# A change to a kernel

A Trainium2 kernel in raw Bass. Each change is traced through the code before it is run; then its result is given, and at the end why.

## The inputs

From the reference program:

~~~python
D_MODEL = 1024
BATCH = 1
SEQ = 256
DEPTH = 2
HEAD_DIM = 64
H_A = 4
H_B = 4
H_C = 8
D_MIX = (H_A + H_B + H_C) * HEAD_DIM
IDX_HEADS = 8
IDX_DIM = 64
TOPK_MAX = 256
DILATIONS = ((128, 1), (512, 4), (2048, 16))
Q_BLOCK = 128
D_FF = 2816
N_MOD = 9
IN_COLS = 3 * D_MIX + IDX_HEADS * IDX_DIM + IDX_DIM + IDX_HEADS
EPS = 1e-6
kernel_name = 'hybrid_dsa_stickbreak_dilated_macaron_adaln'
_drawn_inputs = setup_inputs
def setup_inputs(seed: int = 0) -> dict:
    key = jax.random.key(seed)
    ks = jax.random.split(key, 24)
    f32 = jnp.float32
    L, D = DEPTH, D_MODEL
    def nrm(k, shape, scale):
        return jax.random.normal(k, shape, f32) * scale
    def gain(k, shape):
        return 1.0 + 0.05 * jax.random.normal(k, shape, f32)
    return {
        'x': nrm(ks[0], (BATCH, SEQ, D), 1.0),
        'c': nrm(ks[1], (BATCH, D), 1.0),
        'w_ada': nrm(ks[2], (L, D, N_MOD * D), 0.5 * D ** -0.5),
        'b_ada': nrm(ks[3], (L, N_MOD * D), 0.02),
        'norm_ffn1': gain(ks[4], (L, D)),
        'w_gate1': nrm(ks[5], (L, D, D_FF), D ** -0.5),
        'w_up1': nrm(ks[6], (L, D, D_FF), D ** -0.5),
        'w_down1': nrm(ks[7], (L, D_FF, D), D_FF ** -0.5),
        'norm_mix': gain(ks[8], (L, D)),
        'w_in': nrm(ks[9], (L, D, IN_COLS), D ** -0.5),
        'qn_a': gain(ks[10], (L, HEAD_DIM)),
        'kn_a': gain(ks[11], (L, HEAD_DIM)),
        'qn_c': gain(ks[12], (L, HEAD_DIM)),
        'kn_c': gain(ks[13], (L, HEAD_DIM)),
        'g_out': gain(ks[14], (L, D_MIX)),
        'w_out': nrm(ks[15], (L, D_MIX, D), D_MIX ** -0.5),
        'norm_ffn2': gain(ks[16], (L, D)),
        'w_gate2': nrm(ks[17], (L, D, D_FF), D ** -0.5),
        'w_up2': nrm(ks[18], (L, D, D_FF), D ** -0.5),
        'w_down2': nrm(ks[19], (L, D_FF, D), D_FF ** -0.5),
    }
def setup_inputs(seed=0):
    import zlib
    import numpy as np
    out = dict(_drawn_inputs(seed))
    spreads = {}
    factors = {'norm_ffn1': 3.479,
     'qn_a': 6.543,
     'kn_a': 7.548,
     'qn_c': 5.5,
     'kn_c': 6.939,
     'norm_ffn2': 4.286}
    for name, (base, spread) in spreads.items():
        noise = np.random.default_rng([zlib.crc32(name.encode()), seed]).standard_normal(out[name].shape)
        drawn = base * np.exp(spread * noise) if base else spread * noise
        out[name] = jnp.asarray(drawn.astype(out[name].dtype))
    for name, factor in factors.items():
        out[name] = (out[name] * factor).astype(out[name].dtype)
    return out
~~~

## The kernel

This version passes the check below. Parts that the changes do not touch are left out, as marked.

~~~python
from contextlib import ExitStack
import numpy as np
import concourse.bass as bass
from concourse import mybir
F32 = mybir.dt.float32
F32R = mybir.dt.float32r
BF16 = mybir.dt.bfloat16
I32 = mybir.dt.int32
ALU = mybir.AluOpType
ACT = mybir.ActivationFunctionType
AX_X = mybir.AxisListType.X
P = 128
# ... lines 13 to 18 left out
CW = 256
NSLOT = 3
N_MOD = 9
# ... lines 22 to 26 left out
def build(nc, x, c, w_ada, b_ada, norm_ffn1, w_gate1, w_up1, w_down1, norm_mix, w_in, qn_a, kn_a, qn_c, kn_c,
          g_out, w_out, norm_ffn2, w_gate2, w_up2, w_down2, out):
    _, S, D = x.shape
    L = w_in.shape[0]
    FF = w_gate1.shape[2]
    KT = D // P
    TT = S // P
    NF = FF // CW
    FT = FF // P
    HALF = 512
# ... lines 37 to 42 left out
    NC = len(CHUNKS)
    NORMED = [n for n, (k, _) in enumerate(CHUNKS) if k in ("ka", "qa", "kc", "qc")]
    GAIN = {"qa": 0, "ka": 1, "qc": 2, "kc": 3}
    OUT_CHUNKS = [(0, 1), (1, 1), (2, 1), (3, 1), (4, 2), (6, 2)]
    U_FFN = (0, NF + NC // NSLOT + len(OUT_CHUNKS) // NSLOT)
    U_IN = NF
    U_OUT = NF + NC // NSLOT
    U_LAYER = U_FFN[1] + NF
    ADA_L = N_MOD * D // CW
    AHEAD = 2 * D // CW
# ... lines 53 to 59 stand in the diff
    v_gate2, v_up2, v_down2 = map(wide, (w_gate2, w_up2, w_down2))
    v_in, v_out, v_ada = map(wide, (w_in, w_out, w_ada))
    x_v = x.rearrange("b (t p) d -> p (b t) d", p=P)
    out_v = out.rearrange("b (t p) d -> p (b t) d", p=P)
    ctx = ExitStack()
    with ctx:
        def sb(name, shape, dt=F32):
            return ctx.enter_context(nc.sbuf_tensor(name, shape, dt))
        def sem(name):
            return ctx.enter_context(nc.semaphore(name))
        raws = sb("raw", [P, NSLOT, 8 * CW])
        raw = [raws[:, k, :] for k in range(NSLOT)]
        whi = [sb(f"whi{k}", [P, 8 * CW], F32R) for k in range(NSLOT)]
        wlo = [sb(f"wlo{k}", [P, 8 * CW], F32R) for k in range(NSLOT)]
        ada = sb("ada", [P, 2, KT, CW])
        xs = sb("xs", [P, TT, D])
        xn = sb("xn", [P, TT, D])
        hTf = sb("hTf", [P, KT, S])
        hhi = sb("hhi", [P, KT, S], F32R)
        hlo = sb("hlo", [P, KT, S], F32R)
        gate = sb("gate", [P, D])
# ... lines 81 to 90 left out
        ident = sb("ident", [P, P])
        ones = sb("ones", [P, P])
# ... lines 93 to 99 stand in the diff
        gulo = sb("gulo", [P, 2 * S], F32R)
        top8 = sb("top8", [P, 8])
        cT = sb("cT", [P, KT])
        acc = sb("acc", [P, 2, CW])
        modc = sb("modc", [P, (N_MOD + 2) * KT])
        biasL = sb("biasL", [P, N_MOD, KT])
        cols = sb("cols", [P, L, KT, 13])
        colL = sb("colL", [P, KT, 13])
        qkg = sb("qkg", [P, L, 4])
        qkgL = sb("qkgL", [P, 4])
        modAB = sb("modAB", [P, 2 * KT])
# ... lines 111 to 118 left out
        heads = room[:, 0:16, :]
        vs = room[:, 16:24, :].rearrange("p (t k) s -> p t (k s)", t=TT)
        qk1, qcT, kcT, qbT, kbT = (heads[:, a:b, :] for a, b in ((0, 4), (4, 8), (8, 12), (12, 14), (14, 16)))
        modB, modA = modAB[:, 0:KT], modAB[:, KT:2 * KT]
# ... lines 123 to 130 stand in the diff
        guf = eb[:, 2 * S:4 * S]
        zf = hTf[:, :, :].rearrange("p k s -> p (k s)")
        z0 = zf[:, 0:GRP * S].rearrange("p (h s) -> p h s", h=GRP)
# ... lines 134 to 145 stand in the diff
        maskC = xn[:, 0, 3 * S:4 * S]
        PS = [ctx.enter_context(nc.psum_tensor(f"bank{i}", [P, HALF], F32)) for i in range(8)]
        DB = PS[0:4]
        GB, UB0, UB1, SB_ = PS[4], PS[5], PS[6], PS[7]
        PROJ = [PS[0], PS[1], PS[7]]
        EVEN, ODD, SSB, TRB, PVB = PS[3], PS[4], PS[2], PS[5], PS[6]
        CUM = (PS[2], PS[0], PS[1])
        raw_full = [sem(f"raw_full{k}") for k in range(NSLOT)]
# ... lines 154 to 160 stand in the diff
        modc_read = sem("modc_read")
        gate_done = sem("gate_done")
        gate_read = sem("gate_read")
        bias_full = [sem(f"bias_full{k}") for k in range(2)]
        x_in = sem("x_in")
# ... lines 166 to 169 left out
        tables = sem("tables")
        silu_c = sem("silu_c")
# ... lines 172 to 175 left out
        tp_done = sem("tp_done")
        hTf_ready = sem("hTf_ready")
        mods_ready = sem("mods_ready")
# ... lines 179 to 188 left out
        x_ready = sem("x_ready")
# ... lines 190 to 232 left out
        def at_cols(start, n):
            return slice(start, start + n) if isinstance(start, int) else bass.ds(start, n)
        def turn(l, n):
            return l * U_LAYER + n
        def copied(n):
            return sum(m not in NORMED for m in range(n + 1))
        def nth(l, per_layer, n):
            return l * per_layer + n
        def ada_turn(l, slot, n):
# ... lines 242 to 247 stand in the diff
        NN = 4 * TT
        NORM_AT = {0: 0, 1: 1, 3: 2, 2: 3}
        @block.sync
        def _(sp):
            sp.dma_start(cT[:, :], c.rearrange("b (k p) -> p (b k)", p=P), allow_slow_non_contiguous=True).then_inc(c_in, 16)
# ... lines 253 to 264 stand in the diff
                sp.dma_start(dst, src).then_inc(raw_full[slot], 16)
            def gate_up(use, k0, f0, wg, wu):
# ... lines 267 to 290 stand in the diff
                    if n == QA - 1:
                        for m in (QA - 1, QA):
                            sp.wait_ge(split_done[m % NSLOT], turn(l, U_IN + m // NSLOT) + 1)
                    fill(n % NSLOT, turn(l, U_IN + n // NSLOT), chunk_cols(raw[n % NSLOT], w),
                         v_in[:, bass.ds(k_in, KT), col:col + w], waited=n in (QA - 1, QA))
                for n, (k0, nk) in enumerate(OUT_CHUNKS):
                    fill(n % NSLOT, turn(l, U_OUT + n // NSLOT),
# ... lines 298 to 304 stand in the diff
            sp.wait_ge(x_out, 16 * TT)
        @block.gpsimd
        def _(pool):
            def fill(slot, turn_, row, col):
                pool.wait_ge(ada_used[slot], turn_)
                pool.dma_start(ada[:, slot, :, :], v_ada[:, row, col]).then_inc(ada_full[slot], 16)
# ... lines 311 to 325 stand in the diff
                for n in range(MID):
                    m = AHEAD + 2 * NF + n
# ... lines 328 to 336 stand in the diff
            act.activation(cT[:, :], cT[:, :], ACT.Silu).then_inc(silu_c, 1)
            def split_hi(slot, use, pieces=None):
                act.wait_ge(raw_full[slot], (use + 1) * 16)
                if pieces is None:
                    pieces = [(whi[slot][:, :], raw[slot][:, :])]
                for dst, src in pieces:
                    last = act.activation(dst, src, ACT.Copy)
                last.then_inc(hi_full[slot], 1)
            def root(t, counts):
                act.drain()
                for a, b in ((0, 1),) if len(counts) == 1 else ((0, 2), (2, 3)):
                    act.activation(rs[:, t, a:b], ss[:, t, a:b], ACT.Ln, scale=1.0 / counts[a], bias=eps[:, :])
                act.drain()
                act.activation(rs[:, t, 0:len(counts)], rs[:, t, 0:len(counts)], ACT.Exp, scale=-0.5).then_inc(rs_ready, 1)
            def boundary(l, n, x_done):
                for t in range(TT):
                    act.wait_ge(x_ready, x_done + t + 1)
                    act.activation(xn[:, t, :], xs[:, t, :], ACT.Square, accum_out=ss[:, t, 0:1])
# ... lines 355 to 361 stand in the diff
                for t in range(TT):
                    act.wait_ge(tp_done, nth(l, 4 * 2 * TT, (NORM_AT[n] * TT + t) * 2 + 1))
                    for k in range(4):
                        dst, src = hTf[:, k, t * P:(t + 1) * P], TPB[t][0][:, k * P:(k + 1) * P]
                        if n < 3:
                            act.activation(dst, src, ACT.Identity, scale=modA[:, k:k + 1], bias=modB[:, k:k + 1])
                        else:
                            act.activation(dst, src, ACT.Identity, scale=colL[:, k, 12:13])
                    act.drain()
                    act.wait_ge(hTf_ready, nth(l, NN, NORM_AT[n] * TT + t + 1))
# ... lines 372 to 392 stand in the diff
                pieces = None
                if CHUNKS[n][0] == "ki":
                    r = chunk_cols(raw[slot])
# ... lines 396 to 418 left out
            def inv_rms(l, n):
# ... lines 420 to 424 left out
                act.drain()
# ... lines 426 to 445 left out
            def softplus_log(l, st):
                z, e = ((z0, e0), (z1, e1))[st]
                act.wait_ge(pair_read, nth(l, 8, PAIR_READS.index(f"Z{st}") + 1))
                act.activation(e, z, ACT.Abs)
                act.drain()
                act.activation(e, e, ACT.Exp, scale=-1.0)
                act.drain()
                act.activation(e, e, ACT.Ln, bias=1.0).then_inc(ln_ready, 1)
            def stick_exps(l):
                for j in range(3):
# ... lines 456 to 467 stand in the diff
                for n in range(NC + 1):
                    if n >= 2 and n - 2 in NORMED:
# ... lines 470 to 508 left out
                for n in range(NSLOT, len(OUT_CHUNKS)):
# ... lines 510 to 512 left out
                    split_hi(k, turn(l, U_OUT + 1), [(whi[k][:, 0:nk * D], raw[k][:, 0:nk * D])])
                for k in range(2):
# ... lines 515 to 527 stand in the diff
            dve.memset(eps[:, :], EPS)
            dve.drain()
# ... lines 530 to 533 left out
            dve.tensor_scalar(upper[:, :], upper_i, 0.0, None, ALU.is_ge).then_inc(tables, 1)
# ... lines 535 to 538 left out
            dve.drain()
# ... lines 540 to 543 left out
            dve.drain()
            dve.tensor_tensor(tmpf, tmpf, maskC, ALU.add)
            dve.drain()
            dve.scalar_tensor_tensor(tmpf, distf, float(DILATIONS[0][0]), tmpf, ALU.is_le, ALU.add)
            dve.drain()
            dve.tensor_tensor(tmpf, tmpf, ge0, ALU.mult)
            dve.drain()
            dve.tensor_scalar(maskC, tmpf, 0.0, NEG, ALU.is_equal, ALU.mult)
            for m in (2, 3):
                dve.drain()
                dve.tensor_scalar(ge0, tmpf, float(m), float(np.log(m)), ALU.is_equal, ALU.mult)
                dve.drain()
                dve.tensor_tensor(maskC, maskC, ge0, ALU.add)
            dve.drain()
# ... lines 558 to 560 left out
            for h in range(H_C):
                dve.scalar_tensor_tensor(aliC[:, h, :], distf, -s_c[h], maskC, ALU.mult, ALU.add)
# ... lines 563 to 572 stand in the diff
                        dve.tensor_scalar(sums, chunks[:, :, k, :], cT[:, 0:1], None, ALU.mult)
                    else:
                        last = dve.scalar_tensor_tensor(sums, chunks[:, :, k, :], cT[:, k:k + 1], sums, ALU.mult, ALU.add)
# ... lines 576 to 581 stand in the diff
                weigh_rows(sums, ada[:, slots[0]:slots[-1] + 1, :, :])
                for slot in slots:
                    dve.drain().then_inc(ada_used[slot], 1)
            def weigh_mid(l, m):
                sums = acc[:, m:m + 1, :] if m < 2 else held[:, 0:CW].rearrange("p (a n) -> p a n", a=1)
                weigh_ada([ada_turn(l, m % 2, NF + m // 2 + 1)], [m % 2], sums)
            def read_modc(done, dst, bank):
                dve.wait_ge(modc_done, done)
                return dve.tensor_copy(dst, bank)
            def open_gate(l, n):
                dve.wait_ge(bias_full[GATE_BIAS[n]], 16 * (l + 1 if n == 1 else nth(l, 2, n // 2 + 1)))
# ... lines 593 to 597 left out
            def split_lo(slot, use, pieces=None):
                dve.wait_ge(hi_full[slot], use + 1)
                if pieces is None:
                    pieces = [(wlo[slot][:, :], raw[slot][:, :], whi[slot][:, :])]
                for dst, src, hi in pieces:
                    last = dve.tensor_tensor(dst, src, hi.bitcast(F32), ALU.subtract)
                last.then_inc(split_done[slot], 1)
            def refine(l, n, t, groups, counts):
                dve.wait_ge(rs_ready, nth(l, NN, NORM_AT[n] * TT + t + 1))
                for a, b in ((0, 1),) if groups == 1 else ((0, 2), (2, 3)):
                    dve.tensor_scalar(var[:, t, a:b], ss[:, t, a:b], 1.0 / counts[a], EPS, ALU.mult, ALU.add)
                dve.tensor_tensor(tn[:, t, 0:groups], rs[:, t, 0:groups], rs[:, t, 0:groups], ALU.mult)
                dve.drain()
                dve.tensor_tensor(tn[:, t, 0:groups], tn[:, t, 0:groups], var[:, t, 0:groups], ALU.mult)
                dve.drain()
                dve.tensor_scalar(tn[:, t, 0:groups], tn[:, t, 0:groups], -0.5, 1.5, ALU.mult, ALU.add)
                dve.drain()
                src = xs if n < 3 else xn
                for cut, g in (((0, HALF), 0), ((HALF, D), 0)) if n < 3 else (((0, 256), 0), ((256, 512), 1), ((512, D), 2)):
                    last = dve.tensor_scalar(xn[:, t, cut[0]:cut[1]], src[:, t, cut[0]:cut[1]], rs[:, t, g:g + 1], tn[:, t, g:g + 1], ALU.mult, ALU.mult)
                    if cut[1] in (HALF, D):
                        last.then_inc(xn_ready, 1)
            def transposed(l, n, gain, shift):
                for t in range(TT):
                    dve.wait_ge(tp_done, nth(l, 4 * 2 * TT, (NORM_AT[n] * TT + t) * 2 + 2))
                    bank = TPB[t][1]
                    for k in range(4):
                        last = dve.tensor_scalar(hTf[:, 4 + k, t * P:(t + 1) * P], bank[:, k * P:(k + 1) * P], gain[:, 4 + k:5 + k],
# ... lines 626 to 631 stand in the diff
                    dve.tensor_tensor(hlo[:, :, tok], hTf[:, :, tok], hhi[:, :, tok].bitcast(F32), ALU.subtract).then_inc(h_ready, 1)
            def modulation(l, n, sums):
                dve.drain()
                if n == 1:
                    dve.wait_ge(modc_done, MODC_PRE + nth(l, MODC_L, 1))
# ... lines 637 to 645 stand in the diff
            def residual(l, n):
                if n != 1:
                    open_gate(l, n)
                dve.drain()
                for t in range(TT):
                    dve.wait_ge(d_done, nth(l, NB * TT, n * TT + t + 1))
                    for half in range(2):
                        cut = slice(half * HALF, (half + 1) * HALF)
                        dve.tensor_tensor(xn[:, t, cut], DB[2 * t + half][:, :], gate[:, cut], ALU.mult)
                    dve.drain()
                    if n == 1:
# ... lines 657 to 671 stand in the diff
                    cut = slice(ft * S, (ft + 1) * S)
                    dve.wait_ge(u_done, n * 2 + ft + 1)
                    dve.tensor_tensor(guf[:, cut], silu[:, cut], (UB0, UB1)[ft][:, 0:S], ALU.mult).then_inc(gu_ready, 1)
                    dve.wait_ge(guhi_ready, n * 2 + ft + 1)
# ... lines 676 to 688 stand in the diff
                pieces = None
                if CHUNKS[n][0] == "ki":
                    r, w, v = chunk_cols(raw[slot]), chunk_cols(whi[slot]), chunk_cols(wlo[slot])
# ... lines 692 to 703 left out
            def weigh(l, j):
# ... lines 705 to 709 left out
                for h in range(n_heads):
# ... lines 711 to 718 left out
                    dve.drain()
                if j != 1:
                    dve.scalar_tensor_tensor(sc, sc, HD ** -0.5 * H_I ** -0.5, causal[:, S - w:S], ALU.mult, ALU.add)
                    dve.drain()
            def take_top(t, rounds):
                sc = score[:, t, 0:P * (t + 1)]
                for _ in range(rounds):
                    dve.max(top8[:, :], sc)
                    dve.drain()
                    dve.match_replace(sc, top8[:, :], sc, TAKEN)
                    dve.drain()
            def select(t):
                w = P * (t + 1)
                dve.tensor_scalar(selb[:, t * P:t * P + w], score[:, t, 0:w], TAKEN, NEG, ALU.not_equal, ALU.mult)
                dve.drain()
            def logits(l, job):
# ... lines 735 to 739 left out
                dve.wait_ge(pair_done, nth(l, len(PAIRS), PAIRS.index(job) + 1))
                if j >= 3:
                    dve.wait_ge(tr_done, nth(l, len(TRS), TRS.index((SOFT[j - 3], int(SOFT[j - 3][-1]))) + 1))
# ... lines 743 to 746 left out
                dve.drain()
                if job[0] == "A":
                    t = int(job[-1])
                    dve.tensor_tensor(lg, lg, selb[:, t * P:t * P + w].unsqueeze(1).to_broadcast([P, GRP, w]), ALU.add)
                    dve.drain()
                dve.tensor_reduce(mx[:, j, :], lg, AX_X, ALU.max)
                dve.drain()
                dve.tensor_scalar(mx[:, j, :], mx[:, j, :], -1.0, None, ALU.mult).then_inc(logits_ready, 1)
            def read_out(l, job):
                t = int(job[-1])
                off = {"A": 0, "B": H_A * HD}.get(job[0], (H_A + H_B) * HD + (int(job[1]) * GRP * HD if job[0] == "C" else 0))
                if job[0] != "B":
# ... lines 759 to 761 left out
                    dve.drain()
                dve.wait_ge(pv_done, nth(l, len(PVS), PVS.index(job) + 1))
# ... lines 764 to 767 left out
                else:
                    dve.tensor_tensor(dst.rearrange("p (h d) -> p h d", h=GRP), src.rearrange("p (h d) -> p h d", h=GRP),
                                      rsm[:, j, :].unsqueeze(2).to_broadcast([P, GRP, HD]), ALU.mult).then_inc(o_read, 1)
            def stick_logits(l, st):
                z = (z0, z1)[st]
                w = S - st * P
                dve.wait_ge(pair_done, nth(l, len(PAIRS), PAIRS.index(f"Z{st}") + 1))
# ... lines 775 to 782 left out
            def minus_cum(l):
                for j in range(3):
                    part = z1 if j == 2 else z0[:, 2 * j:2 * j + 2, :]
# ... lines 786 to 807 stand in the diff
                mix_split(l, 1)
                for n in range(NC + 1):
# ... lines 810 to 813 left out
                    if n == 0:
                        open_gate(l, 1)
                        off = 6 * KT
                        read_modc(MODC_PRE + nth(l, MODC_L, 2), modc[:, off:off + 12], PS[1][:, 0:12]).then_inc(modc_read, 1)
# ... lines 818 to 871 left out
                for n in range(NSLOT, len(OUT_CHUNKS)):
                    k = n % NSLOT
                    nk = OUT_CHUNKS[n][1]
                    split_lo(k, turn(l, U_OUT + 1), [(wlo[k][:, 0:nk * D], raw[k][:, 0:nk * D], whi[k][:, 0:nk * D])])
                    if n == NSLOT:
                        weigh_mid(l, 2)
                split_lo(0, turn(l, U_FFN[1]))
                modulation(l, 2, modc[:, 6 * KT:8 * KT])
# ... lines 880 to 887 stand in the diff
            pe.wait_ge(rows_in, 5 * 16)
            for l in range(L):
                for k in range(KT):
                    o = (l * KT + k) * 13
                    last = pe.transpose(PS[0][:, o:o + 13], rows[:, l, k * P:(k + 1) * P], ident[0:13, 0:13])
# ... lines 893 to 897 left out
            def sum_ada(ready, slots, bank, at_=0, sums=acc):
                pe.wait_ge(acc_ready, ready)
                for slot in slots:
                    for j in range(CT):
# ... lines 902 to 914 stand in the diff
                if halves[-1] == 1:
                    last.then_inc(gate_done, 1)
            def turn_h(l, n):
                for t in range(TT):
                    for half in range(2):
                        pe.wait_ge(xn_ready, nth(l, 2 * NN, (NORM_AT[n] * TT + t) * 2 + half + 1))
                        for k in range(4):
                            kk = half * 4 + k
                            last = pe.transpose(TPB[t][half][:, k * P:(k + 1) * P], xn[:, t, kk * P:(kk + 1) * P], ident[:, :])
                        last.then_inc(tp_done, 1)
# ... lines 925 to 928 left out
            def by_high(l, n, ps, wh, wl):
# ... lines 930 to 933 left out
                for k in range(KT):
# ... lines 935 to 942 stand in the diff
                    last = by_high(l, 2 * which, GB[:, ft * S:(ft + 1) * S], wh[:, :, ft * P:(ft + 1) * P], wl[:, :, ft * P:(ft + 1) * P])
                last.then_inc(g_done, 1)
                pe.wait_ge(split_done[1], use + 2)
                wh, wl = chunk_cols(whi[1]), chunk_cols(wlo[1])
                for ft in range(2):
                    for k in range(KT):
                        last = three((UB0, UB1)[ft][:, 0:S], wh[:, k, ft * P:(ft + 1) * P], wl[:, k, ft * P:(ft + 1) * P],
                                     hhi[:, k, :], hlo[:, k, :], k == 0, k == KT - 1)
                    last.then_inc(u_done, 1)
                if is_last:
                    pe.wait_ge(silu_ready, n + 1)
                    spread_gate(l, 2 * which, 0)
                def down(ft, t, close):
                    tok = slice(ft * S + t * P, ft * S + (t + 1) * P)
                    for half in range(2):
                        w = slice(ft * D + half * HALF, ft * D + (half + 1) * HALF)
                        last = three(DB[2 * t + half][:, :], guhi[:, tok], gulo[:, tok], whi[2][:, w], wlo[2][:, w], False, close)
                    return last
                pe.wait_ge(gulo_ready, n * 2 + 1)
                if is_last:
                    spread_gate(l, 2 * which, 1)
                    down(0, 0, False)
                else:
                    for t in range(TT):
                        down(0, t, False)
                pe.wait_ge(split_done[2], use + 2)
                pe.wait_ge(gulo_ready, n * 2 + 2)
                if is_last:
                    down(1, 0, True).then_inc(d_done, 1)
                    down(0, 1, False)
                    down(1, 1, True).then_inc(d_done, 1)
                else:
                    for t in range(TT):
                        down(1, t, False)
            def ffn(l, which):
                for b in range(4):
                    if b == 3:
                        wait_high(l, 2 * which)
                    pe.matmul(DB[b][:, :], zero16[:, :], zero16[:, :].unsqueeze(1).to_broadcast([P, HALF // P, P]), start=True, stop=False)
                with pe.Fori(0, NF - 1) as i:
                    ffn_step(l, which, i, False)
                ffn_step(l, which, NF - 1, True)
            def project(l, n):
# ... lines 986 to 988 left out
                pe.wait_ge(split_done[slot], turn(l, U_IN + n // NSLOT) + 2)
                if n >= 3:
                    if n - 3 in NORMED:
                        pe.wait_ge(proj_dve, nth(l, len(NORMED), NORMED.index(n - 3) + 1))
# ... lines 993 to 1023 left out
            def pair(l, job, products):
# ... lines 1025 to 1027 left out
                elif j >= 1:
                    if PAIRS[j - 1][:3] == "rel":
                        pe.wait_ge(rel_read, nth(l, 3, j))
                    else:
                        pe.wait_ge(pair_read, nth(l, 8, PAIR_READS.index(PAIRS[j - 1]) + 1))
# ... lines 1033 to 1038 left out
            def relevance(l, j):
# ... lines 1040 to 1043 left out
                heads = {0: range(8), 1: range(4), 2: range(4, 8)}[j]
# ... lines 1045 to 1086 left out
            def values(l, job):
# ... lines 1088 to 1093 left out
                else:
                    pe.wait_ge(pT_ready, nth(l, len(TRS), TRS.index((job, t)) + 1))
                    off = 0 if job[0] == "A" else (H_A + H_B) * HD + int(job[1]) * GRP * HD
                    probs = lambda b, h: pT[:, TRS.index((job, b)) % 3, h, :]
                if last_in_bank(PV_BANK, n):
                    pe.wait_ge(o_read, nth(l, len(PVS), last_in_bank(PV_BANK, n)))
                for h in range(GRP):
                    for b in range(t + 1):
# ... lines 1102 to 1124 stand in the diff
                    if n - 1 in NORMED:
                        sum_squares(l, n - 1)
# ... lines 1127 to 1156 left out
                for n, (k0, nk) in enumerate(OUT_CHUNKS):
                    slot = n % NSLOT
                    pe.wait_ge(split_done[slot], turn(l, U_OUT + n // NSLOT) + 2)
# ... lines 1160 to 1182 left out
                            last.then_inc(d_done, 1)
                    if n < len(OUT_CHUNKS) - 1:
# ... lines 1185 to 1191 stand in the diff
    import numpy as _np
    import concourse.bacc as _bacc
# ... lines 1194 to 1206 left out
~~~

## The check

Each version is built for the chip and then run in the instruction-level simulator with its race detector on. The run must end, and the outputs must be finite and agree with the reference within bounds. A version can fail by a data race, a semaphore race, a deadlock, NaN or inf, wrong values, a read of memory that it has not written, or a refusal by the build. The simulator fills memory that was never written with NaN and refuses most reads of bytes that still belong to an earlier tile.

## Change 1, to the kernel above

~~~diff
--- before.py
+++ after.py
@@ -53,7 +53,7 @@
     MID = ADA_L - 3 * NF
     CT = CW // P
     assert MID == 3 and KT * N_MOD == ADA_L * CT
-    ADA_PRE = 2
+    ADA_PRE = 1
     ADA_TURNS = (NF + 2 + NF, NF + 1)
     wide = lambda w: w.rearrange("l (k p) n -> p (l k) n", p=P)
     v_gate, v_up, v_down = map(wide, (w_gate1, w_up1, w_down1))
@@ -93,7 +93,8 @@
         heads1 = sb("heads1", [P, P])
         upper = sb("upper", [P, P])
         zero16 = sb("zero16", [P, P], BF16)
-        LG = [sb(f"LG{k}", [P, 4 * S]) for k in range(2)]
+        LGs = sb("LG", [P, 8 * S])
+        LG = [LGs[:, k * 4 * S:(k + 1) * 4 * S] for k in range(2)]
         pT = sb("pT", [P, 3, GRP, P])
         eb = sb("eb", [P, GRP * (S + P)])
         guhi = sb("guhi", [P, 2 * S], F32R)
@@ -123,8 +124,10 @@
         held = room[:, :, :].rearrange("p k s -> p (k s)")
         GATE_HELD = (0, 3 * D, 0)
         GATE_BIAS = (0, 1, 0)
-        pre_ada = [ada[:, :, :, :]] + [raws[:, 0:2, :].rearrange("p a (k n) -> p a k n", k=KT), heads[:, :, :].rearrange("p (a k) n -> p a k n", a=2)] + [ada[:, :, :, :]]
-        pre_acc = [acc[:, 0:2, :]] + [w.rearrange("p (a n) -> p a n", a=2) for w in (gate[:, 0:HALF], gate[:, HALF:D], eb[:, 0:HALF])]
+        pre_ada = [ada[:, 0:1, :, :], ada[:, 1:2, :, :]] + [heads[:, 8 * k:8 * k + 8, :].unsqueeze(1) for k in range(2)] \
+            + [LGs[:, :].rearrange("p (a k n) -> p a k n", a=1, k=KT), hTf[:, :, :].unsqueeze(1)] + [ada[:, 0:1, :, :], ada[:, 1:2, :, :]]
+        WEIGHED = (1, 3, 5, 7)
+        pre_acc = {1: acc[:, 0:1, :], 3: acc[:, 1:2, :], 5: gate[:, 0:CW].unsqueeze(1), 7: gate[:, CW:2 * CW].unsqueeze(1)}
         rows = vs[0:N_MOD + 4, :, :]
         score = acc
         silu = eb[:, 0:2 * S]
@@ -134,12 +137,8 @@
         z1 = zf[:, GRP * S:GRP * (S + P)].rearrange("p (h s) -> p h s", h=GRP)
         e0 = eb[:, 0:GRP * S].rearrange("p (h s) -> p h s", h=GRP)
         e1 = eb[:, GRP * S:GRP * (S + P)].rearrange("p (h s) -> p h s", h=GRP)
-        disti = hTf[:, 0, :].bitcast(I32)
-        dm4 = hTf[:, 1, :].bitcast(I32)
-        dm16 = hTf[:, 2, :].bitcast(I32)
-        strict_i = hTf[:, 3, :].bitcast(I32)
-        upper_i = hTf[:, 4, 0:P].bitcast(I32)
-        ident_i = hTf[:, 5, 0:P].bitcast(I32)
+        disti, dm4, dm16, strict_i = (eb[:, k * S:(k + 1) * S].bitcast(I32) for k in range(4))
+        upper_i = eb[:, 4 * S:4 * S + P].bitcast(I32)
         distf = xn[:, 0, 0:S]
         ge0 = xn[:, 0, S:2 * S]
         tmpf = xn[:, 0, 2 * S:3 * S]
@@ -154,7 +153,7 @@
         hi_full = [sem(f"hi_full{k}") for k in range(NSLOT)]
         split_done = [sem(f"split_done{k}") for k in range(NSLOT)]
         ada_full = [sem(f"ada_full{k}") for k in range(2)]
-        pre_full = [sem(f"pre_full{k}") for k in range(2)]
+        pre_full = [sem(f"pre_full{m}") for m in range(6)]
         ada_used = [sem(f"ada_used{k}") for k in range(2)]
         acc_ready = sem("acc_ready")
         modc_done = sem("modc_done")
@@ -242,6 +241,7 @@
             return ADA_PRE + l * ADA_TURNS[slot] + n
         MODC_PRE = 1
         MODC_L = 4
+        ACC_PRE = len(WEIGHED)
         ACC_L = NF + MID + NF
         NB = 3
         GROUPS = [H_A * HD, H_B * HD, H_C * HD]
@@ -253,12 +253,11 @@
             sp.dma_start(rows[0:N_MOD, :, :], b_ada.rearrange("l (m d) -> m l d", d=D)).then_inc(rows_in, 16)
             for n, g in enumerate((norm_ffn1, norm_mix, norm_ffn2, g_out)):
                 sp.dma_start(rows[N_MOD + n:N_MOD + n + 1, :, :], g.rearrange("(a l) d -> a l d", a=1)).then_inc(rows_in, 16)
+            sp.dma_start(xs[:, :, :], x_v).then_inc(x_in, 16)
             for n, g in enumerate((qn_a, kn_a, qn_c, kn_c)):
                 for half in range(2):
                     sp.dma_start(qkg[half * HD:half * HD + HD, :, n], g.rearrange("l p -> p l"),
                                  allow_slow_non_contiguous=True).then_inc(gains_in, 16)
-            sp.wait_ge(ada_full[0], 16)
-            sp.dma_start(xs[:, :, :], x_v).then_inc(x_in, 16)
             def fill(slot, use, dst, src, waited=False):
                 if not waited:
                     sp.wait_ge(split_done[slot], use + 1)
@@ -267,24 +266,24 @@
                 fill(0, use, chunk_cols(raw[0]), wg[:, at_cols(k0, KT), at_cols(f0, CW)])
                 fill(1, use, chunk_cols(raw[1]), wu[:, at_cols(k0, KT), at_cols(f0, CW)])
             def down(use, r0, wd):
-                fill(2, use, raw[2][:, :].rearrange("p (k n) -> p k n", k=2), wd[:, bass.ds(r0, 2), :])
+                fill(2, use, raw[2][:, :].rearrange("p (k n) -> p k n", k=2), wd[:, at_cols(r0, 2), :])
             def gate_bias(l, n):
-                sp.dma_start(LG[GATE_BIAS[n]][:, :], b_ada[bass.ds(l, 1), (3 * n + 2) * D:(3 * n + 3) * D]
+                sp.dma_start(LG[GATE_BIAS[n]][:, :], b_ada[l:l + 1, (3 * n + 2) * D:(3 * n + 3) * D]
                              .rearrange("a d -> (a d)").partition_broadcast(P)).then_inc(bias_full[GATE_BIAS[n]], 16)
             def ffn(l, base, wg, wu, wd, *gates):
                 with sp.Fori(0, NF - 1) as i:
-                    use, k0, f0, r0 = (sp.snap(v) for v in (turn(l, base) + i, l * KT, i * CW + CW, l * FT + i * 2))
+                    use, f0, r0 = (sp.snap(v) for v in (i + turn(l, base), i * CW + CW, i * 2 + l * FT))
                     down(use, r0, wd)
-                    gate_up(sp.snap(use + 1), k0, f0, wg, wu)
+                    gate_up(sp.snap(use + 1), l * KT, f0, wg, wu)
                 for n in gates:
                     gate_bias(l, n)
-                down(turn(l, base) + (NF - 1), sp.snap(l * FT + (NF - 1) * 2), wd)
-            sp.wait_ge(acc_ready, 2)
+                down(turn(l, base) + (NF - 1), l * FT + (NF - 1) * 2, wd)
+            sp.wait_ge(ada_full[0], 16)
             gate_up(0, 0, 0, v_gate, v_up)
             QA = CHUNKS.index(("qa", 0))
-            with sp.Fori(0, L) as l:
+            for l in range(L):
                 ffn(l, U_FFN[0], v_gate, v_up, v_down, 0, 1)
-                k_in = sp.snap(l * KT)
+                k_in = l * KT
                 for n, (kind, part) in enumerate(CHUNKS):
                     w = HD + H_I if kind == "ki" else CW
                     col = at[kind] + part * CW
@@ -298,7 +297,8 @@
                          raw[n % NSLOT][:, 0:nk * D].rearrange("p (k n) -> p k n", k=nk), v_out[:, bass.ds(l * KT + k0, nk), :])
                 gate_up(turn(l, U_FFN[1]), k_in, 0, v_gate2, v_up2)
                 ffn(l, U_FFN[1], v_gate2, v_up2, v_down2, 2)
-                gate_up(turn(l, U_LAYER), sp.snap((l + 1) % L * KT), 0, v_gate, v_up)
+                if l + 1 < L:
+                    gate_up(turn(l, U_LAYER), (l + 1) * KT, 0, v_gate, v_up)
             for t in range(TT):
                 sp.wait_ge(x_ready, NB * TT * L + t + 1)
                 sp.dma_start(out_v[:, t, :], xs[:, t, :]).then_inc(x_out, 16)
@@ -311,15 +311,12 @@
             pool.iota(disti, pattern=[[-1, S]], base=P, channel_multiplier=1).then_inc(iotas, 1)
             pool.iota(strict_i, pattern=[[1, S]], base=0, channel_multiplier=-1).then_inc(iotas, 1)
             pool.iota(upper_i, pattern=[[-1, P]], base=0, channel_multiplier=1).then_inc(iotas, 1)
-            for m in range(AHEAD):
-                pair, k = m // 2, m % 2
-                col = slice(m * CW, (m + 1) * CW)
-                if pair in (1, 2):
-                    pool.dma_start(pre_ada[pair][:, k, :, :], v_ada[:, 0:KT, col]).then_inc(pre_full[pair - 1], 16)
-                else:
-                    fill(k, 1 + pair // 3, slice(0, KT), col)
-            with pool.Fori(0, L) as l:
-                rows_l = pool.snap(l * KT)
+            for m in range(6):
+                pool.dma_start(pre_ada[m][:, 0, :, :], v_ada[:, 0:KT, m * CW:(m + 1) * CW]).then_inc(pre_full[m], 16)
+            for k in range(2):
+                fill(k, 1, slice(0, KT), slice((6 + k) * CW, (7 + k) * CW))
+            for l in range(L):
+                rows_l = l * KT
                 with pool.Fori(0, NF) as i:
                     for k in range(2):
                         fill(k, ada_turn(l, k, i + 1), bass.ds(rows_l, KT), bass.ds(i * (2 * CW) + (AHEAD + k) * CW, CW))
@@ -328,9 +325,9 @@
                     fill(n % 2, ada_turn(l, n % 2, NF + n // 2 + 1), bass.ds(rows_l, KT), slice(m * CW, (m + 1) * CW))
                 with pool.Fori(0, NF - AHEAD) as i:
                     fill(0, ada_turn(l, 0, NF + 2 + i + 1), bass.ds(rows_l, KT), bass.ds(i * CW + (ADA_L - (NF - AHEAD)) * CW, CW))
-                rows_n = pool.snap((l + 1) % L * KT)
-                with pool.Fori(0, AHEAD) as i:
-                    fill(0, ada_turn(l, 0, NF + 2 + NF - AHEAD + i + 1), bass.ds(rows_n, KT), bass.ds(i * CW, CW))
+                if l + 1 < L:
+                    with pool.Fori(0, AHEAD) as i:
+                        fill(0, ada_turn(l, 0, NF + 2 + NF - AHEAD + i + 1), bass.ds(rows_l + KT, KT), bass.ds(i * CW, CW))
         @block.scalar
         def _(act):
             act.wait_ge(c_in, 16)
@@ -355,7 +352,11 @@
                     root(t, [D])
                 if n in (0, 2):
                     act.preload_act_table(ACT.Silu)
+                if l == 0 and n == 0:
+                    split_hi(0, 0)
                 high_of_h(l, n)
+                if l == 0 and n == 0:
+                    split_hi(1, 0)
             def high_of_h(l, n):
                 if n < 3:
                     act.wait_ge(mods_ready, nth(l, NB, n + 1))
@@ -372,21 +373,19 @@
                     act.activation(hhi[:, :, t * P:(t + 1) * P], hTf[:, :, t * P:(t + 1) * P], ACT.Copy).then_inc(hhi_ready, 1)
             def ffn_step(l, which, i, ahead, after):
                 base = turn(l, U_FFN[which])
-                n = nth(l, 2 * NF, which * NF) + i
+                n = i + nth(l, 2 * NF, which * NF)
                 act.wait_ge(g_done, n + 1)
                 act.activation(silu, GB[:, :], ACT.Silu).then_inc(silu_ready, 1)
-                split_hi(2, base + i)
+                split_hi(2, i + base)
                 for ft in range(2):
                     act.wait_ge(gu_ready, n * 2 + ft + 1)
                     act.activation(guhi[:, ft * S:(ft + 1) * S], guf[:, ft * S:(ft + 1) * S], ACT.Copy).then_inc(guhi_ready, 1)
-                    if ft == 0 or ahead:
-                        split_hi(ft, after + i if ahead else after)
-                if not ahead:
-                    split_hi(1, after)
+                    if after is not None:
+                        split_hi(ft, i + after if ahead else after)
             def ffn(l, which, after):
                 with act.Fori(0, NF - 1) as i:
                     ffn_step(l, which, i, True, turn(l, U_FFN[which] + 1))
-                ffn_step(l, which, NF - 1, False, turn(l, after))
+                ffn_step(l, which, NF - 1, False, after and turn(l, after))
                 act.preload_act_table_set("natural_log_exp_and_others")
             def mix_split(l, n):
                 slot = n % NSLOT
@@ -456,12 +455,9 @@
                     act.wait_ge(zc_ready, nth(l, 3, j + 1))
                     part = z1 if j == 2 else z0[:, 2 * j:2 * j + 2, :]
                     act.activation(part, part, ACT.Exp).then_inc(a_ready, 1)
-            act.wait_ge(tables, 2)
-            act.wait_ge(x_in, 16)
+            act.wait_ge(tables, 1)
             act.preload_act_table_set("natural_log_exp_and_others")
-            for k in range(2):
-                split_hi(k, 0)
-            with act.Fori(0, L) as l:
+            for l in range(L):
                 boundary(l, 0, nth(l, NB * TT, 0))
                 ffn(l, 0, U_IN)
                 boundary(l, 1, nth(l, NB * TT, TT))
@@ -515,13 +511,11 @@
                     act.wait_ge(out_done, nth(l, len(OUT_CHUNKS) - 1, NSLOT + k + 1))
                     split_hi(k, turn(l, U_FFN[1]))
                 boundary(l, 2, nth(l, NB * TT, 2 * TT))
-                ffn(l, 1, U_LAYER)
+                ffn(l, 1, U_LAYER if l + 1 < L else None)
         @block.vector
         def _(dve):
             for k in range(NSLOT):
                 dve.sem_inc(split_done[k], 1)
-            for k in range(2):
-                dve.sem_inc(ada_used[k], 1)
             dve.memset(zero16[:, :], 0.0)
             dve.memset(ones[:, :], 1.0)
             dve.memset(heads1[:, :], 0.0)
@@ -563,10 +557,8 @@
             def late_tables():
                 dve.wait_ge(cols_done, 1)
                 dve.tensor_copy(cols[:, :, :, :], PS[0][:, 0:L * KT * 13].rearrange("p (l k m) -> p l k m", l=L, k=KT))
-                dve.wait_ge(x_in, 16)
-                dve.sem_inc(x_ready, TT)
                 dve.wait_ge(gains_in, 8 * 16)
-                dve.drain().then_inc(tables, 1)
+                dve.drain()
             def weigh_rows(sums, chunks):
                 for k in range(KT):
                     if k == 0:
@@ -576,6 +568,11 @@
                     if k < KT - 1:
                         dve.drain()
                 last.then_inc(acc_ready, 1)
+            def weigh_chunk(m):
+                dve.wait_ge(pre_full[m] if m < 6 else ada_full[m - 6], 16)
+                weigh_rows(pre_acc[m], pre_ada[m])
+                if m in (1, 7):
+                    dve.drain().then_inc(ada_used[1], 1)
             def weigh_ada(turns, slots, sums):
                 for slot, n in zip(slots, turns):
                     dve.wait_ge(ada_full[slot], n * 16)
@@ -626,6 +623,8 @@
                                                  None if shift is None else shift[:, 4 + k:5 + k], ALU.mult,
                                                  **({} if shift is None else {"op1": ALU.add}))
                     last.then_inc(hTf_ready, 1)
+                if l == 0 and n == 0:
+                    split_lo(0, 0)
                 for t in range(TT):
                     dve.wait_ge(hhi_ready, nth(l, NN, NORM_AT[n] * TT + t + 1))
                     tok = slice(t * P, (t + 1) * P)
@@ -637,9 +636,10 @@
                 dve.tensor_tensor(modAB[:, :], sums, biasL[:, 3 * n:3 * n + 2, :].rearrange("p m k -> p (m k)"), ALU.add)
                 dve.drain()
                 dve.scalar_tensor_tensor(modA, modA, 1.0, colL[:, :, N_MOD + n], ALU.add, ALU.mult).then_inc(mods_ready, 1)
-            def boundary(l, n):
+            def boundary(l, n, refined=False):
                 for t in range(TT):
-                    refine(l, n, t, 1, [D])
+                    if not refined:
+                        refine(l, n, t, 1, [D])
                     if n == 1 and t == 0:
                         modulation(l, 1, PS[6][:, 0:2 * KT])
                 transposed(l, n, modA, modB)
@@ -657,15 +657,15 @@
                         dve.tensor_tensor(xs[:, t, :], xs[:, t, :], xn[:, t, :], ALU.add).then_inc(x_ready, 1)
                     else:
                         dve.scalar_tensor_tensor(xs[:, t, :], xn[:, t, :], 0.5, xs[:, t, :], ALU.mult, ALU.add).then_inc(x_ready, 1)
-            def ffn_step(l, which, i, ahead, after):
+            def ffn_step(l, which, i, ahead, after, weighs=True):
                 base = turn(l, U_FFN[which])
-                n = nth(l, 2 * NF, which * NF) + i
+                n = i + nth(l, 2 * NF, which * NF)
                 if which == 0:
-                    weigh_ada([ada_turn(l, k, i + 1) for k in range(2)], [0, 1],
+                    weigh_ada([i + ada_turn(l, k, 1) for k in range(2)], [0, 1],
                               held[:, at_cols(i * (2 * CW), 2 * CW)].rearrange("p (a n) -> p a n", a=2))
-                else:
-                    weigh_ada([ada_turn(l, 0, NF + 2 + i + 1)], [0], held[:, at_cols(i * CW + CW, CW)].rearrange("p (a n) -> p a n", a=1))
-                dve.wait_ge(hi_full[2], base + i + 1)
+                elif weighs:
+                    weigh_ada([i + ada_turn(l, 0, NF + 2 + 1)], [0], held[:, at_cols(i * CW + CW, CW)].rearrange("p (a n) -> p a n", a=1))
+                dve.wait_ge(hi_full[2], i + (base + 1))
                 dve.tensor_tensor(wlo[2][:, 0:D], raw[2][:, 0:D], whi[2][:, 0:D].bitcast(F32), ALU.subtract)
                 dve.wait_ge(silu_ready, n + 1)
                 for ft in range(2):
@@ -676,13 +676,18 @@
                     dve.tensor_tensor(gulo[:, cut], guf[:, cut], guhi[:, cut].bitcast(F32), ALU.subtract).then_inc(gulo_ready, 1)
                     if ft == 0:
                         dve.tensor_tensor(wlo[2][:, D:2 * D], raw[2][:, D:2 * D], whi[2][:, D:2 * D].bitcast(F32), ALU.subtract).then_inc(split_done[2], 1)
-                split_lo(0, after + i if ahead else after)
+                if after is not None:
+                    split_lo(0, i + after if ahead else after)
                 if ahead:
-                    split_lo(1, after + i)
+                    split_lo(1, i + after)
             def ffn(l, which, after):
-                with dve.Fori(0, NF - 1) as i:
+                last_ada = which == 1 and l + 1 == L
+                with dve.Fori(0, MID if last_ada else NF - 1) as i:
                     ffn_step(l, which, i, True, turn(l, U_FFN[which] + 1))
-                ffn_step(l, which, NF - 1, False, turn(l, after))
+                if last_ada:
+                    with dve.Fori(MID, NF - 1) as i:
+                        ffn_step(l, which, i, True, turn(l, U_FFN[which] + 1), False)
+                ffn_step(l, which, NF - 1, False, after and turn(l, after), not last_ada)
                 residual(l, 2 * which)
             def mix_split(l, n):
                 slot = n % NSLOT
@@ -786,22 +791,26 @@
                     dve.wait_ge(cum_done, nth(l, 3, j + 1))
                     dve.tensor_tensor(part, part, CUM[j][:, :].rearrange("p (h s) -> p h s", h=4 if j == 2 else 2), ALU.subtract).then_inc(zc_ready, 1)
             dve.wait_ge(silu_c, 1)
-            for n in range(AHEAD // 2):
-                if n in (1, 2):
-                    dve.wait_ge(pre_full[n - 1], 2 * 16)
-                    weigh_rows(pre_acc[n], pre_ada[n])
+            dve.wait_ge(silu_c, 1)
+            weigh_chunk(1)
+            dve.wait_ge(x_in, 16)
+            dve.sem_inc(x_ready, TT)
+            weigh_chunk(3)
+            for t in range(TT):
+                refine(0, 0, t, 1, [D])
+            late_tables()
+            weigh_chunk(5)
+            weigh_chunk(7)
+            for l in range(L):
+                dve.tensor_copy(colL[:, :, :], cols[:, l, :, :])
+                dve.tensor_copy(biasL[:, :, :], cols[:, l, :, 0:N_MOD].rearrange("p k m -> p m k"))
+                dve.tensor_copy(qkgL[:, :], qkg[:, l, :])
+                if l == 0:
+                    dve.wait_ge(modc_done, 1)
+                    modulation(l, 0, PS[3][:, 0:2 * KT])
                 else:
-                    weigh_ada([1 + n // 3] * 2, [0, 1], pre_acc[n])
-            late_tables()
-            split_lo(0, 0)
-            read_modc(1, modc[:, N_MOD * KT:(N_MOD + 2) * KT], SB_[:, 0:2 * KT])
-            dve.drain()
-            with dve.Fori(0, L) as l:
-                dve.tensor_copy(colL[:, :, :], cols[:, bass.ds(l, 1), :, :].rearrange("p a k m -> p (a k) m"))
-                dve.tensor_copy(biasL[:, :, :], cols[:, bass.ds(l, 1), :, 0:N_MOD].rearrange("p a k m -> p m (a k)"))
-                dve.tensor_copy(qkgL[:, :], qkg[:, bass.ds(l, 1), :].rearrange("p a k -> p (a k)"))
-                modulation(l, 0, modc[:, N_MOD * KT:(N_MOD + 2) * KT])
-                boundary(l, 0)
+                    modulation(l, 0, modc[:, N_MOD * KT:(N_MOD + 2) * KT])
+                boundary(l, 0, l == 0)
                 split_lo(1, turn(l, U_FFN[0]))
                 ffn(l, 0, U_IN)
                 boundary(l, 1)
@@ -880,8 +889,9 @@
                 residual(l, 1)
                 boundary(l, 2)
                 split_lo(1, turn(l, U_FFN[1]))
-                ffn(l, 1, U_LAYER)
-                read_modc(MODC_PRE + nth(l, MODC_L, 4), modc[:, N_MOD * KT:(N_MOD + 2) * KT], PS[6][:, 0:2 * KT])
+                ffn(l, 1, U_LAYER if l + 1 < L else None)
+                if l + 1 < L:
+                    read_modc(MODC_PRE + nth(l, MODC_L, 4), modc[:, N_MOD * KT:(N_MOD + 2) * KT], PS[6][:, 0:2 * KT])
         @block.tensor
         def _(pe):
             pe.wait_ge(tables, 1)
@@ -902,13 +912,21 @@
                         last = pe.matmul(bank[:, at_:at_ + 1], sums[:, slot, j * P:(j + 1) * P], ones[:, 0:1], start=True, stop=True)
                         at_ += 1
                 return last
+            def dot_chunk(m):
+                pe.wait_ge(pre_full[m] if m < 6 else ada_full[m - 6], 16)
+                for j in range(CT):
+                    for k in range(KT):
+                        last = pe.matmul(PS[3][:, m * CT + j:m * CT + j + 1], pre_ada[m][:, 0, k, j * P:(j + 1) * P], cT[:, k:k + 1],
+                                         start=k == 0, stop=k == KT - 1)
+                if m in (0, 6):
+                    last.then_inc(ada_used[0], 1)
             def sum_held(ready, at_, count, bank):
                 pe.wait_ge(acc_ready, ready)
                 for j in range(count):
                     last = pe.matmul(bank[:, j:j + 1], held[:, at_ + j * P:at_ + (j + 1) * P], ones[:, 0:1], start=True, stop=True)
                 last.then_inc(modc_done, 1)
             def spread_gate(l, n, *halves):
-                pe.wait_ge(acc_ready, nth(l, ACC_L, AHEAD // 2 + (2, NF, NF + MID + 3)[n]))
+                pe.wait_ge(acc_ready, nth(l, ACC_L, ACC_PRE + (2, NF, NF + MID + 3)[n]))
                 for half in halves:
                     at_ = GATE_HELD[n] + half * HALF
                     last = pe.matmul(GATES[n][half][:, :], ones[:, :], held[:, at_:at_ + HALF], start=True, stop=True)
@@ -935,8 +953,8 @@
                     last = pe.matmul(ps, wh[:, k, :], hlo[:, k, :], start=False, stop=k == KT - 1)
                 return last
             def ffn_step(l, which, i, is_last):
-                use = turn(l, U_FFN[which]) + i
-                n = nth(l, 2 * NF, which * NF) + i
+                use = i + turn(l, U_FFN[which])
+                n = i + nth(l, 2 * NF, which * NF)
                 pe.wait_ge(split_done[0], use + 2)
                 wh, wl = chunk_cols(whi[0]), chunk_cols(wlo[0])
                 for ft in range(2):
@@ -1102,23 +1120,31 @@
                         last = pe.matmul(PV_BANK[n][:, h * HD:(h + 1) * HD], probs(b, h), vs[:, b, off + h * HD:off + (h + 1) * HD],
                                          start=(b == 0), stop=(b == t))
                 last.then_inc(pv_done, 1)
-            for n in range(AHEAD // 2):
-                last = sum_ada(n + 1, [0, 1], SB_, n * 2 * CT, pre_acc[n])
+            pe.wait_ge(silu_c, 1)
+            for m in range(AHEAD):
+                if m in WEIGHED:
+                    last = sum_ada(WEIGHED.index(m) + 1, [0], PS[3], m * CT, pre_acc[m])
+                    continue
+                if m == 6:
+                    turn_h(0, 0)
+                if m % 2 == 0:
+                    dot_chunk(m)
             last.then_inc(modc_done, 1)
-            with pe.Fori(0, L) as l:
-                turn_h(l, 0)
+            for l in range(L):
+                if l > 0:
+                    turn_h(l, 0)
                 ffn(l, 0)
-                sum_held(nth(l, ACC_L, AHEAD // 2 + 6), D, 2 * KT, PS[6])
+                sum_held(nth(l, ACC_L, ACC_PRE + 6), D, 2 * KT, PS[6])
                 turn_h(l, 1)
                 spread_gate(l, 1, 0, 1)
-                sum_held(nth(l, ACC_L, AHEAD // 2 + NF), 4 * D, 12, PS[1])
+                sum_held(nth(l, ACC_L, ACC_PRE + NF), 4 * D, 12, PS[1])
                 wait_high(l, 1)
                 for n in range(NC):
                     project(l, n)
                     if n == 3:
                         pe.wait_ge(gate_read, nth(l, NB, 2))
                         for m in range(2):
-                            last = sum_ada(nth(l, ACC_L, AHEAD // 2 + NF + m + 1), [m], PVB, m * CT)
+                            last = sum_ada(nth(l, ACC_L, ACC_PRE + NF + m + 1), [m], PVB, m * CT)
                         last.then_inc(modc_done, 1)
                     if n in (3, 4, 5):
                         relevance(l, n - 3)
@@ -1185,7 +1211,8 @@
                         last.then_inc(out_done, 1)
                 turn_h(l, 2)
                 ffn(l, 1)
-                sum_held(nth(l, ACC_L, AHEAD // 2 + NF + MID + NF), D, 2 * KT, PS[6])
+                if l + 1 < L:
+                    sum_held(nth(l, ACC_L, ACC_PRE + NF + MID + NF), D, 2 * KT, PS[6])
 _INS = ['x', 'c', 'w_ada', 'b_ada', 'norm_ffn1', 'w_gate1', 'w_up1', 'w_down1', 'norm_mix', 'w_in', 'qn_a', 'kn_a',
         'qn_c', 'kn_c', 'g_out', 'w_out', 'norm_ffn2', 'w_gate2', 'w_up2', 'w_down2']
 def kernel(**inputs):
~~~

### Trace

1. Hunks in order.
- ADA_PRE 2→1.
- LG becomes two views of one LGs [P, 8S].
- pre_ada/pre_acc are rebuilt over ada, heads, LGs, hTf, acc, gate.
- Iota scratch moves hTf→eb and the name ident_i goes.
- pre_full 2→6; ACC_PRE=4 is added.
- sp: xs load is earlier, gate_up waits ada_full[0], the l loop is Python, the tail refill is conditional.
- pool: six direct loads plus two fills; the next-layer prefetch is conditional.
- act: split_hi(0,0) and split_hi(1,0) move into the first boundary; tables 2→1; after may be None.
- dve: ada_used seeds go, late_tables loses x_in and its inc, weigh_chunk, early refine, split_lo(0,0) in transposed, last FFN loop is split.
- pe: dot_chunk into PS[3], turn_h(0,0) before m=6, last sum_held conditional.

2. Shapes. NF=11, AHEAD=8, MID=3, KT=8, CT=2. pre_ada has 2+2+2+2=8 entries. LGs is 2048 floats = 1·8·256. `heads[:, 8 * k:8 * k + 8, :].unsqueeze(1)` is [P,1,8,256], as is hTf. The keys of pre_acc match WEIGHED, each [P,1,256], so sum_ada with slot 0 is in bounds. eb holds 1536 floats and upper_i ends at 1152. SBUF does not grow.

3. Does ada_used still count without seeds? Slot 0: `if m in (0, 6)` on PE gives 1 and 2. Slot 1: `if m in (1, 7)` on DVE gives 1 and 2. Pool's fill(k,1) waits 1, i.e. the first reader of ada[k]. The first loop fill waits ada_turn(0,k,1)=2, i.e. chunk 6 or 7 read. Middle, i=5: fill waits 7 = 2 plus five weighs (i=0..4). ada_full: fill(k,1) gives 16, the first loop fill 32, and weigh_ada waits 2·16. Layer 1 slot 0 starts at 1+24+1=26 = 2 plus layer 0's 24 weighs. The counts agree.

4. Two engines increment ada_used[0]; can a wait be met by the wrong one? DVE's first increment there follows ada_full[0]≥32, whose DMA was issued after ada_used[0]≥2, both from PE. So PE's two are always first.

5. acc_ready: chunks 1,3,5,7 give 1..4; PE waits index+1. ACC_PRE=4 equals the old AHEAD//2. modc_done gets 1 in the preamble, then four per layer. In the last layer the fourth is skipped with its only reader, the conditional read_modc.

6. Startup deadlock? PE dot_chunk(0) needs pre_full[0] and silu_c, behind PE's waits for tables and rows_in. DVE weighs 1, then x_in, `dve.sem_inc(x_ready, TT)`, then weighs 3. ACT needs tables 1, then x_ready, and posts rs_ready before split_hi(0,0). DVE refines t=0,1, then late_tables needs cols_done, posted by PE beforehand. Chunk 5 gives acc_ready 3; PE at m=5 passes, turn_h(0,0) finds xn_ready, dot_chunk(6) finds ada_full[0]=16. Chunk 7 gives acc_ready 4, PE posts modc_done 1, DVE modulates. ACT's split_hi(0,0) needs raw_full[0], hence sp's ada_full[0]≥16, hence PE chunk 0 only. No cycle.

7. ACT Square writes xn[:,0,:], where distf and maskC lived. Could it overtake DVE's aliC reads, as sem_inc is no completion? Between them `dve.drain().then_inc(ada_used[1], 1)` for m=1 drains the engine. Closed there. That drain is also after `eps` and the tables; eps itself is drained before tables' increment.

8. The first two slots. ACT: split_hi(0,0), high_of_h, split_hi(1,0). DVE: hTf upper half, split_lo(0,0), hhi_ready, then split_lo(1,0). DVE posts hTf_ready before waiting hi_full[0], already earned. hi_full[1] comes after hhi_ready, before which DVE asks nothing of it. Each slot is split once for use 0; split_done becomes 2, PE waits use+2=2.

9. heads: chunk 2 is read by PE and first overwritten by weigh_ada in ffn, after DVE's modc_done≥1; chunk 3 is DVE's own read, with drains between it and that overwrite. hTf: the DMA of chunk 5 is read by DVE before mods_ready, which ACT awaits before writing hTf. LGs: the gate_bias DMA follows nine loop refills that need split_done[2] from DVE steps, which need PE's g_done. gate: the PE read of chunk 7 precedes modc_done 1. raws is no longer borrowed, so raw fills need only the split seed. eb: ACT's silu write waits g_done, long after DVE's table reads.

10. PS[3] arithmetic. dot_chunk(m) accumulates over k with start=k==0 for each column m·2+j, each group finished before the next opens. The Trainium skill's PSUM page says first_mm clears bits over the bank, not data, so finished columns remain. Columns 0..15 are shift then scale, as modulation(l,0) takes them. `lhsT.T @ rhs` with weights [128,128] and cT[:,k:k+1] gives the wanted column.

11. Does turn_h(0,0), between columns 0..11 and 12..15, overwrite PS[3]? TPB's definition is left out. Printed evidence is indirect: layer 0's PE overwrites DB[3] only after wait_high, which could mean TPB contains PS[3] or be placement. Modulation(l,1) reads PS[6] between refine t=0 and t=1, which fits a TPB of banks 4..7 with PS[6] among t=1's. Nothing printed settles it. Were PS[3] among them, the result would be wrong values.

12. PS[3] read against ffn's zeroing: `if b == 3: wait_high` comes after hhi, which needs mods_ready, which is incremented after modulation read PS[3]. late_tables reads PS[0] before chunk 7, PE zeroes PS[0] after acc_ready 4. Closed.

13. Last layer. Pool fills NF−AHEAD=3; DVE weighs i=0..2 (MID=3), then i=3..9 and i=10 with weighs False. spread_gate(2) wants ACC_PRE+25+11+3+3=46; DVE reaches 4+25+11+3+3=46. after=None skips split_hi for ft 0 and 1 and split_lo for slot 0 at i=10, matching sp's skipped gate_up. In layer 0, `after and turn(l, after)` has U_IN=11, truthy. In the not-ahead step ACT splits 0 then 1 as before.

14. Removed names. ident_i is neither filled by a printed iota nor in a printed use; lines 530-533 are left out, and upper_i (p−j) would serve ident. tables≥2 has no printed waiter left. bass.ds with a Python integer is used in sp and pool; ts(i, 128) is described for ordinary integers too.

15. Weighing: counts, startup order and buffer reuse all close; what stays open is the unprinted TPB. The riskiest new access is the PS[3] column set held across turn_h(0,0), whose later overwrite is closed by `wait_high` at b==3. If it fails, wrong values would be first. The forecast is a pass.

Verdict before the run: it passes the check (chance of passing: 80 in 100).

### Result

The version failed with a data race.

~~~text
RaceCondition: Single-core race (core 0)
READ(modAB) without proper synchronization with prior op WRITE(modAB) which is DVE instruction #86, but this READ is only synchronized with DVE instructions through #85.
Prior Instruction I-1405 : DVE TensorScalarPtr out=[dt.float32@modAB_set+8:[[16, 128], [1, 8]]] in=[dt.float32@modAB_set+8:[[16, 128], [1, 8]], 1, dt.float32@colL_set+9:[[104, 128], [13, 8]]] op0=AluOpType.add reverse0=False op1=AluOpType.mult reverse1=False apply_transpose=False is_tensor_scalar_addr=False is_scalar_tensor_tensor=True is_tensor_tensor_scan=False negate_second_output=False  update:S[mods_ready]++1
Current Instruction I-1407 : DVE TensorScalarPtr wait:S[tp_done]>=2 out=[dt.float32@hTf_set+1024:[[2048, 128], [1, 128]]] in=[dt.float32@bank5_set:[[512, 128], [1, 128]], dt.float32@modAB_set+12:[[16, 128], [1, 1]], dt.float32@modAB_set+4:[[16, 128], [1, 1]]] op0=AluOpType.mult reverse0=False op1=AluOpType.add reverse1=False apply_transpose=False is_tensor_scalar_addr=False is_scalar_tensor_tensor=False is_tensor_tensor_scan=False negate_second_output=False 
~~~

## Trying a fix

The prior instruction is the last one of `modulation(0, 0, ...)`: it writes `modA`, eight columns from modAB+8, as DVE instruction #86. The current one is the first `tensor_scalar` of `transposed`, into hTf+1024 (k=4), whose pointer scalars are modAB+12 (`modA[:, 4:5]`) and modAB+4 (`modB`). It is synchronized with DVE only through #85, and program order does not make a same-engine read after write safe. `tp_done` comes from PE transposes of `xn` that never wait on `mods_ready`. Formerly the drains inside `refine` stood between the two; `boundary(l, 0, l == 0)` skips them in layer 0. The repair must finish #86 before `transposed` reads it. A drain on the `refined` path does so; every other boundary still has `refine` after its modulation, so none needs another.

~~~diff
--- before.py
+++ after.py
@@ -643,4 +643,6 @@
                     if n == 1 and t == 0:
                         modulation(l, 1, PS[6][:, 0:2 * KT])
+                if refined:
+                    dve.drain()
                 transposed(l, n, modA, modB)
             def residual(l, n):
~~~

The drain completes the write of `modA` before any pointer-scalar read in `transposed`, for both t. It increments nothing, so no count moves, and it waits only on earlier DVE work, so it cannot close a cycle. The last-layer FFN steps that no longer weigh also lose drains, but `guhi_ready`, `u_done` and `hi_full` order their accesses, and `residual` drains itself. A fault hidden in later or left-out code is the remaining risk; a pass is expected. Chance of passing: 85 in 100.

The patched version passed the check.

The run confirms that the added `dve.drain()` removes the reported race and that no further fault shows; it was not run on a chip. The patch cures the fault: it runs only in layer 0's first boundary and keeps the early `refine`. The cover through #85 fits the drain inside `modulation` that stands just before #86, not the reader's own wait: the transposes behind `tp_done` follow only older DVE work. A drain at the end of `modulation` would also serve, but would run at every modulation.

## Why change 1 failed

The deciding rule is in the message and in the Trainium skill's VectorE page: same-engine order does not make a read-after-write safe. Before the change, the three `dve.drain()` calls in `refine` protected these lines. The page measured stale `[P,1]` scalar operands on trn2 when the reader was the very next DVE op, as here. Its measured writer was `tensor_reduce` and here it is `scalar_tensor_tensor`, so stale operands on a chip are likely but were not shown.

The trace in hindsight. The fault lies between steps 6 and 8. Step 6 follows DVE as far as "DVE modulates", and step 8 picks it up at "hTf upper half"; neither asks what separates the write of `modA` from its read on the same engine. Step 12 followed `mods_ready` to ACT only. Step 15 is false where it leaves only TPB open and forecasts a pass: this read on the same engine was open too, and a data race came first, not wrong values.

The diff line `if not refined:` before `refine(l, n, t, 1, [D])` skips, for each `t`, five arithmetic statements (six instructions at n = 0) and three drains. Step 6 treated that block only as something moved earlier. With l = 0 and n = 0 the loop body does nothing, which was readable before the run.

Step 11 left the transposes' banks open. The message shows bank5 as the source of one transposed half, and the patched version keeps the same PS[3] plan and passes, so the wrong values feared there did not appear in the simulator.

To carry over. When a block is moved or skipped on the Vector or Scalar engine, list the drains and waits it contained and check each write before it against the first read after it, per-partition scalar operands included. A semaphore wait in that gap counts only if its increment comes after the write has completed.
